# A change to a kernel

A Trainium2 kernel in Tile. Each change is traced through the code before it is run; then its result is given, and at the end why.

## The inputs

From the reference program:

~~~python
D_MODEL = 1024
BATCH = 1
SEQ = 128
DEPTH = 2
DEC_BATCH = 1
DEC_SEQ = 512
PAST_LEN = 128
GRID_W = 64
POS_BASE = 10000.0
EPS = 1e-6
N_MOD = 9
D_FF = 2816
N_HEADS_A = 16
HEAD_DIM_A = 64
D_INNER_A = N_HEADS_A * HEAD_DIM_A
N_GROUPS_A = 2
D_STATE = 128
CONV_A = 5
SSD_CHUNK = 128
D_XBC = D_INNER_A + 2 * N_GROUPS_A * D_STATE
POOL_WINDOWS = (2, 4, 8, 16)
N_POOL_GROUPS = len(POOL_WINDOWS)
POOL_GROUP_DIM = 128
D_POOL = N_POOL_GROUPS * POOL_GROUP_DIM
D_IN_EVEN = D_INNER_A + D_XBC + 2 * N_HEADS_A + D_POOL
D_OUT_EVEN = D_INNER_A + D_POOL
N_HEADS_C = 8
MLP_CHUNK = 128
D_C = 1024
HEAD_DIM_C = D_C // N_HEADS_C
D_D = 1024
CONV_D = 31
D_IN_ODD = 2 * D_C + 2 * D_D
D_OUT_ODD = D_C + D_D
N_EVEN = (DEPTH + 1) // 2
N_ODD = DEPTH // 2
kernel_name = 'hybrid_ssd_pool_gmlp_conformer_diffusion_step'
_first_inputs = setup_inputs
_narrow_inputs = setup_inputs
~~~

The reference program's inputs, by name, type and shape:

~~~text
x_prompt: float32 [1, 128, 1024]
x_sample: float32 [1, 512, 1024]
c: float32 [1, 1024]
state_ssd: float32 [1, 1, 2, 16, 64, 128]
c_ctx: float32 [1024]
w_mod: float32 [2, 1024, 9216]
b_mod: float32 [2, 9216]
norm_g: float32 [2, 3, 1024]
ffn_w_gate: float32 [2, 2, 1024, 2816]
ffn_w_up: float32 [2, 2, 1024, 2816]
ffn_w_down: float32 [2, 2, 2816, 1024]
ev_w_in: float32 [1, 1024, 3104]
ev_conv_w: float32 [1, 5, 1536]
ev_conv_b: float32 [1, 1536]
ev_dt_bias: float32 [1, 2, 16]
ev_a_log: float32 [1, 2, 16]
ev_d_skip: float32 [1, 16]
ev_ssd_norm_g: float32 [1, 1024]
ev_pool_w: float32 [1, 4, 128, 128]
ev_pool_scale: float32 [1, 512]
ev_w_out: float32 [1, 1536, 1024]
od_w_in: float32 [1, 1024, 4096]
od_v_ln_g: float32 [1, 1024]
od_v_ln_b: float32 [1, 1024]
od_sp_w: float32 [1, 8, 128, 128]
od_sp_b: float32 [1, 8, 128]
od_dw_w: float32 [1, 31, 1024]
od_dw_b: float32 [1, 1024]
od_cn_g: float32 [1, 1024]
od_cn_b: float32 [1, 1024]
od_w_out: float32 [1, 2048, 1024]
final_norm_g: float32 [1024]
~~~

## The kernel

This version passes the check below. Parts that the changes do not touch are left out, as marked.

~~~python
from contextlib import ExitStack
import numpy as np
import concourse.bass as bass
import concourse.bacc as bacc
import concourse.tile as tile
from concourse import mybir
from concourse.bass_utils import run_bass_kernel_spmd
F32 = mybir.dt.float32
F32R = mybir.dt.float32r
AF = mybir.ActivationFunctionType
ALU = mybir.AluOpType
PSUM = bass.MemoryType.PSUM
P = 128
D = 1024
KC = 8
T = 640
TH = 320
NP_TOK = 128
NCH = 5
DFF = 2816
NJ = 22
DEPTH = 2
# ... lines 23 to 28 stand in the diff
CONV_A = 5
CONV_D = 31
A, B = 0, 1
SL = (slice(0, TH), slice(TH, T))
SEGS = (((0, 128, 1), (128, 320, 0)), ((320, 640, 0),))
CV = {}
_o = 0
for _n, _w in (("b_mod", 2 * 72), ("norm_g", 2 * 3 * 8), ("final_g", 8), ("ev_cw", 5 * 12), ("ev_cb", 12),
               ("ssd_g", 8), ("pool_s", 4), ("dskip", 8), ("dw_w", 31 * 8), ("dw_b", 8), ("cn_g", 8),
               ("cn_b", 8), ("vln_g", 8), ("vln_b", 8)):
    CV[_n] = _o
    _o += _w
NCV = _o
def build(tc, ap):
    nc = tc.nc
# ... lines 44 to 56 stand in the diff
            return f"{p}_{uid[0]}"
# ... lines 58 to 70 stand in the diff
            return pspool.tile([P, cols], F32, tag="ps", name=nm("ps"))
        cv = cpool.tile([P, NCV], F32, name="cv")
        cst = cpool.tile([P, 3, P], F32, name="cst")
        ident, tri_le, tri_ge = cst[:, 0, :], cst[:, 1, :], cst[:, 2, :]
# ... lines 75 to 77 left out
        mod = cpool.tile([P, DEPTH, NMOD, KC, 2], F32, name="mod")
# ... lines 79 to 81 left out
        def cvc(name, i):
            o = CV[name] + i
            return cv[:, o:o + 1]
# ... lines 85 to 89 left out
        for L in range(DEPTH):
# ... lines 91 to 118 left out
                    add_unit(("ood", m), ap["woo"][m, :, 8 * P:16 * P], 8, 128)
            ffn_units(1)
        loaded = {}
        wpos = [0]
# ... lines 123 to 132 stand in the diff
        def prefetch(i):
            while wpos[0] < len(plan) and wpos[0] <= i:
                load_unit(plan[wpos[0]])
                wpos[0] += 1
        index = {k: i for i, k in enumerate(plan)}
        def W(key):
            prefetch(index[key] + LOOK)
            return loaded[key]
        mst = {}
        def open_mod():
            mst["ctx"] = ExitStack()
            mst["pool"] = mst["ctx"].enter_context(tc.tile_pool(name=nm("modw"), bufs=1, side="right",
                                                                reuse_waits="tile"))
            mst["crow"] = [mst["pool"].tile([P, D], F32, tag=f"crow{i}", name=nm("crow")) for i in range(2)]
            for i, t in enumerate(mst["crow"]):
                nc.scalar.dma_start(out=t, in_=ap["cc"][i].partition_broadcast(P))
# ... lines 149 to 158 stand in the diff
        items = mod_items()
        done = set()
        def mod_item(L, idx, c):
            w = mst["pool"].tile([P, D], F32, tag="wm", name=nm("wm"), bufs=2)
            nc.sync.dma_start(out=w, in_=ap["wm"][L, idx * KC + c])
            for cond in range(2):
                junk = mst["pool"].tile([P, D], mybir.dt.bfloat16, tag="junk", name=nm("junk"), bufs=1)
# ... lines 166 to 170 left out
                V.tensor_scalar(out=m, in0=m, scalar1=1.0, scalar2=cvc("norm_g", (L * 3 + idx // 3) * 8 + c),
                                op0=ALU.add, op1=ALU.mult)
# ... lines 173 to 184 left out
        def mcol(L, idx, c, cond):
            return mod[:, L, idx, c, cond:cond + 1]
        x = [slab() for _ in range(KC)]
        acc = [None, None]
        def stats(H, src):
            sq = tmp()
            S.activation(out=sq, in_=src, func=AF.Square)
            if acc[H] is None:
                acc[H] = sq
            else:
                V.tensor_add(acc[H], acc[H], sq)
        def finish(H):
            ps = psum()
            TE.matmul(ps[:, :TH], lhsT=ones_d, rhs=acc[H], start=True, stop=True)
            rs = tmp()
            S.activation(out=rs, in_=ps[:, :TH], func=AF.Sqrt, bias=eps_t)
            V.reciprocal(rs, rs)
            acc[H] = None
            return rs
# ... lines 204 to 220 stand in the diff
            TE.matmul(ps, lhsT=wl, rhs=xh, start=False, stop=stop)
        def run_units(H, keys, hnh, hnl, kouter=False, mid=None):
            pss = []
            ws = []
            for key in keys:
                ws.append(W(key))
                pss.append(psum())
            def one(i, k):
                wh, wl = ws[i]
                m = units[keys[i]][2]
                mm3(pss[i][:m, :TH], wh[:, k, :], wl[:, k, :], hnh[k][:, SL[H]], hnl[k][:, SL[H]], k == 0, k == 7)
            if kouter:
                for k in range(8):
                    for i in range(len(keys)):
                        one(i, k)
                    if mid and k in mid:
                        mid[k]()
            else:
                for i in range(len(keys)):
                    for k in range(8):
                        one(i, k)
            return pss
# ... lines 243 to 247 left out
        def out_task(H, m, key, sh, sl, L, gidx, last):
            wh, wl = W(key)
            n = len(sh)
            ps = psum()
            for k in range(n):
                mm3(ps[:, :TH], wh[:, k, :], wl[:, k, :], sh[k][:, SL[H]], sl[k][:, SL[H]], k == 0, k == n - 1)
            x_update(H, m, ps, L, gidx)
            if last:
                stats(H, x[m][:, SL[H]])
        def out_phase(keys, sh, sl, L, gidx, last, nxt=None, lag=3):
# ... lines 258 to 263 left out
            for i in range(8 + lag):
                if i < 8:
                    seq.append((A, i))
                if i >= lag:
                    seq.append((B, i - lag))
            ra = None
            for (H, m) in seq:
# ... lines 271 to 279 stand in the diff
            hnh = [None] * KC
# ... lines 281 to 296 stand in the diff
            hh, hl = {}, {}
            def post(H, j, pg, pu):
                if j not in hh:
                    hh[j] = slab(F32R, "p")
                    hl[j] = slab(F32R, "p")
                sg = tmp()
# ... lines 303 to 317 stand in the diff
                        pg, pu = run_units(H, keys[j], hnh, hnl)
                        post(H, j, pg, pu)
                    pump(3 if (L, f) == (0, 0) else 2)
                if gi < len(GROUPS) - 1:
                    need_mod(L, ig)
                    out_phase([("d", L, f, gi, m) for m in range(8)], [hh[j] for j in range(j0, j1)],
                              [hl[j] for j in range(j0, j1)], L, ig, False)
            def last(nxt):
                j0, j1 = GROUPS[-1]
                out_phase([("d", L, f, len(GROUPS) - 1, m) for m in range(8)], [hh[j] for j in range(j0, j1)],
                          [hl[j] for j in range(j0, j1)], L, ig, True, nxt)
            return last
        def c5(t):
            return t.rearrange("p (c t) -> p c t", t=P)
        def psum5():
            return ((psum(), 0, 3), (psum(), 3, 5))
        def ps5_at(ps, c, rows=slice(0, P)):
            t, c0, _ = ps[0] if c < 3 else ps[1]
            return t[rows, (c - c0) * P:(c - c0 + 1) * P]
        def even(prev):
            first = [("ei", "dt"), ("ei", 0), ("ei", 1), ("ei", 2)]
# ... lines 339 to 345 stand in the diff
            def pad_tile(n, zeros):
                t = ph.tile([P, n], F32, tag="s", name=nm("pad"))
                for a, b in zeros:
                    G.memset(t[:, a:b], 0.0)
                return t
            def fill(H, ps, pad, p0, s0):
                o = SL[H].start
# ... lines 353 to 356 left out
            bc = {}
            xs = {}
            z = {}
            def conv_post(H, u, ps):
                if H == A:
                    pads[u] = pad_tile(646, ((0, 2), (130, 132), (644, 646)))
                fill(H, ps, pads[u], 2, 132)
                if H == A:
                    return
                pad = pads.pop(u)
                ci = u + 8 if u < 4 else u - 4
                ac = ph.tile([P, 642], F32, tag="s", name=nm("cacc"))
                V.tensor_scalar(out=ac, in0=pad[:, 0:642], scalar1=cvc("ev_cw", ci), scalar2=cvc("ev_cb", ci),
                                op0=ALU.mult, op1=ALU.add)
                for i in range(1, CONV_A):
                    V.scalar_tensor_tensor(out=ac, in0=pad[:, i:i + 642], scalar=cvc("ev_cw", i * 12 + ci), in1=ac,
                                           op0=ALU.mult, op1=ALU.add)
                o = slab(F32, "p")
                S.activation(out=o[:, 0:128], in_=ac[:, 0:128], func=AF.Silu)
                S.activation(out=o[:, 128:640], in_=ac[:, 130:642], func=AF.Silu)
                if u < 4:
                    bc[u] = o
                else:
                    xs[u - 4] = o
            pooled = {}
            yph, ypl = {}, {}
            def pool_post(H, u, ps):
# ... lines 384 to 391 left out
                lo, hi = 0, 664
                sh = 1
                for step in range(g + 1):
                    nx = ph.tile([P, 664], F32, tag="s", name=nm("pl"))
                    if step == 0:
                        V.tensor_add(nx[:, 1:664], pad[:, 0:663], pad[:, 1:664])
                        lo, hi = 1, 664
                    else:
                        V.tensor_add(nx[:, lo + sh:hi - sh], cur[:, lo:hi - 2 * sh], cur[:, lo + 2 * sh:hi])
                        lo, hi = lo + sh, hi - sh
# ... lines 402 to 409 left out
            def pool_mm(g):
                yph[g] = slab(F32R)
                ypl[g] = slab(F32R)
                for H in (A, B):
                    ps = psum()
                    TE.matmul(ps[:, :TH], lhsT=poolw[:, g, :], rhs=pooled[g][:, SL[H]], start=True, stop=True)
                    t = tmp()
                    S.activation(out=t, in_=ps[:, :TH], func=AF.Copy, scale=cvc("pool_s", g))
                    split(t, yph[g][:, SL[H]], ypl[g][:, SL[H]])
            poolw = big("poolw", [P, 4, P])
            nc.scalar.dma_start(out=poolw, in_=ap["poolw"].rearrange("p (g d) -> p g d", d=P))
            hrow = big("hrow", [P, 2, 32])
            nc.scalar.dma_start(out=hrow, in_=ap["hrow"][0].partition_broadcast(P))
            sel0 = big("sel0", [64, 32])
            nc.scalar.dma_start(out=sel0, in_=ap["sel"])
            sel = big("sel", [64, 32], F32R)
            V.tensor_copy(sel, sel0)
# ... lines 427 to 433 stand in the diff
            wst = big("wst", [P, NCH, 32])
            rows = big("rows", [64, T], F32R)
            def dt_post(H, ps):
                S.copy(dtr[:, SL[H]], ps[:32, :TH])
            def dt_chain():
                ps = psum()
                pv = ps[:, :160].rearrange("p (c h) -> p c h", h=32)
# ... lines 441 to 447 stand in the diff
                V.scalar_tensor_tensor(out=e, in0=v, scalar=-1.0, in1=v, op0=ALU.mult, op1=ALU.max)
                S.activation(out=e, in_=e, func=AF.Exp, scale=-1.0)
                V.tensor_scalar(out=s, in0=e, scalar1=2.0, scalar2=None, op0=ALU.add)
                V.reciprocal(s, s)
                V.tensor_mul(s, s, e)
                V.tensor_mul(s2, s, s)
                V.tensor_scalar(out=q, in0=s2, scalar1=1.0 / 17.0, scalar2=None, op0=ALU.mult)
                for kk in range(7, 0, -1):
                    V.scalar_tensor_tensor(out=q, in0=q, scalar=1.0 / (2 * kk + 1), in1=s2, op0=ALU.add, op1=ALU.mult)
                V.scalar_tensor_tensor(out=q, in0=q, scalar=1.0, in1=s, op0=ALU.add, op1=ALU.mult)
                V.tensor_scalar(out=v, in0=v, scalar1=0.0, scalar2=None, op0=ALU.max)
# ... lines 459 to 465 stand in the diff
                G.memset(ab, 0.0)
                V.tensor_copy(af[:, :, 0:16], a[:, :, 0:16])
                V.tensor_copy(ab[:, :, 16:32], a[:, :, 16:32])
                pc = psum()
                pv = pc[:, :160].rearrange("p (c h) -> p c h", h=32)
                TE.matmul(pc[:, :160], lhsT=tri_le, rhs=af.rearrange("p c h -> p (c h)"), start=True, stop=False)
                TE.matmul(pc[:, :160], lhsT=tri_ge, rhs=ab.rearrange("p c h -> p (c h)"), start=False, stop=True)
                pt = psum()
# ... lines 474 to 485 left out
                for t, c0, c1 in pr:
                    n = (c1 - c0) * P
                    S.copy(rows[0:32, c0 * P:c1 * P], t[0:32, :n])
                    V.tensor_sub(rows[32:64, c0 * P:c1 * P], t[0:32, :n], rows[0:32, c0 * P:c1 * P])
            btok = {}
            sle, sge = {}, {}
            def b_chain(g):
                ps = psum5()
                for c in range(NCH):
                    TE.matmul(ps5_at(ps, c), lhsT=bc[g][:, c * P:(c + 1) * P], rhs=ident, start=True, stop=True)
                btok[g] = slab()
                for t, c0, c1 in ps:
                    S.copy(btok[g][:, c0 * P:c1 * P], t[:, :(c1 - c0) * P])
            def score_chain(g):
                ps = psum5()
                for c in range(NCH):
                    TE.matmul(ps5_at(ps, c), lhsT=bc[g][:, c * P:(c + 1) * P], rhs=bc[2 + g][:, c * P:(c + 1) * P],
                              start=True, stop=True)
                sle[g], sge[g] = slab(), slab()
                for t, c0, c1 in ps:
                    n = c1 - c0
                    for dst, tri in ((sle[g], tri_le), (sge[g], tri_ge)):
                        V.tensor_mul(c5(dst)[:, c0:c1, :], c5(t[:, :n * P]),
                                     tri[:, None, :].to_broadcast([P, n, P]))
            dt_post(A, pa[0])
            for i in range(3):
                conv_post(A, i, pa[1 + i])
            pb = run_units(B, first, hnh, hnl, kouter=True)
# ... lines 514 to 557 stand in the diff
                        TE.matmul(p[:, i * P:(i + 1) * P], lhsT=btok[g][:, c * P:(c + 1) * P],
                                  rhs=xw[:, c * P:(c + 1) * P], start=True, stop=True)
                    pst.append(p)
                fin = ph.tile([P, 2, P], F32, tag="fin", name=nm("fin"), bufs=1)
                for d in range(2):
                    S.copy(fin[:, d, :], pst[d][:, 0:P])
                nc.sync.dma_start(out=ap["ns"][:, :, j * P:(j + 1) * P].rearrange("d n q -> n d q"), in_=fin)
                for i in range(3):
                    for e in range(2):
# ... lines 567 to 637 stand in the diff
                out_phase([("eoa", m) for m in range(8)], yah, yal, 0, 5, True, nxt)
            return last
        def odd(prev):
            first = [("oga", 0), ("ogg", 0), ("oga", 1), ("ogg", 1)]
            hnh, hnl, pa = boundary(first, 1, 4, 3, prev)
# ... lines 643 to 645 left out
            ph = state["pool"]
            def big(name, shape, dt=F32):
                return ph.tile(shape, dt, tag=name, name=nm(name), bufs=1)
# ... lines 649 to 698 left out
            pb = run_units(B, first, hnh, hnl, kouter=True)
# ... lines 700 to 713 left out
            for q in range(2):
                pv = [psum() for _ in range(NCH)]
                for kp in range(4):
                    wh, wl = W(("ov", q, kp))
# ... lines 718 to 750 left out
            for j in range(8):
                us = []
                for H in (A, B):
                    pu, = run_units(H, [("ou", j)], hnh, hnl)
# ... lines 755 to 775 left out
            for H in (A, B):
# ... lines 777 to 785 left out
                rs = finish(H)
                for j in range(8):
                    t = tmp()
                    V.scalar_tensor_tensor(out=t, in0=co[j][:, SL[H]], scalar=cvc("cn_g", j), in1=rs,
                                           op0=ALU.mult, op1=ALU.mult)
                    S.activation(out=t, in_=t, func=AF.Silu, bias=cvc("cn_b", j))
                    split(t, ydh[j][:, SL[H]], ydl[j][:, SL[H]])
# ... lines 793 to 817 stand in the diff
        pv = odd(pv)
        pv = ffn(1, 1, pv)
        def final(H, rs):
            for c in range(KC):
                t = tmp()
                V.scalar_tensor_tensor(out=t, in0=x[c][:, SL[H]], scalar=cvc("final_g", c), in1=rs,
# ... lines 824 to 831 left out
def constants():
# ... lines 833 to 836 left out
    cst = np.concatenate([eye, le, ge], axis=1)
    sel = np.concatenate([np.eye(32, dtype=f), np.eye(32, dtype=f)], axis=0)
# ... lines 839 to 844 left out
    posr = np.ascontiguousarray(rowp.T.reshape(4, P, 8).transpose(1, 0, 2).reshape(P, 32))
    posc = np.ascontiguousarray(colp.T.reshape(4, P, GRID_W).transpose(1, 0, 2).reshape(P, 4 * GRID_W))
    pinv = np.zeros((4, T), f)
    for gi, win in enumerate(POOL_WINDOWS):
        for o, n in ((0, NP_TOK), (NP_TOK, T - NP_TOK)):
            t = np.arange(n)
# ... lines 851 to 857 stand in the diff
    r = {}
    xt = np.concatenate([i["x_prompt"][0], i["x_sample"][0]], axis=0).T
    r["xT"] = c(xt.reshape(KC, P, T).transpose(1, 0, 2))
    for k, n in (("wg", "ffn_w_gate"), ("wu", "ffn_w_up")):
        r[k] = c(i[n].reshape(DEPTH, 2, KC, P, NJ, P).transpose(0, 1, 4, 3, 2, 5).reshape(DEPTH, 2, NJ, P, D))
    r["wd"] = c(i["ffn_w_down"].reshape(DEPTH, 2, NJ, P, KC, P).transpose(0, 1, 4, 3, 2, 5)
# ... lines 864 to 869 left out
    r["wei"] = blocks(np.concatenate([bb, bx, zz, bp], axis=1))
    r["wdt"] = c(bd.reshape(KC, P, 32).transpose(1, 0, 2).reshape(P, 256))
    r["weo"] = blocks(i["ev_w_out"][0])
    w = i["od_w_in"][0]
    r["woi"] = blocks(np.concatenate([w[:, 0:1024], w[:, 2048:4096]], axis=1))
# ... lines 875 to 880 stand in the diff
        chunk_cols(i["ev_conv_w"][0]), chunk_cols(i["ev_conv_b"][0]), chunk_cols(i["ev_ssd_norm_g"][0]),
        chunk_cols(i["ev_pool_scale"][0]), chunk_cols(np.repeat(i["ev_d_skip"][0], 64)),
        chunk_cols(i["od_dw_w"][0]), chunk_cols(i["od_dw_b"][0]), chunk_cols(i["od_cn_g"][0]),
        chunk_cols(i["od_cn_b"][0]), chunk_cols(i["od_v_ln_g"][0]), chunk_cols(i["od_v_ln_b"][0])], axis=1))
    r["hrow"] = c(np.stack([i["ev_dt_bias"][0].reshape(32), i["ev_a_log"][0].reshape(32)], axis=0)[None])
    r["poolw"] = c(i["ev_pool_w"][0].transpose(1, 0, 2).reshape(P, 512))
# ... lines 887 to 904 left out
~~~

## The check

Each version is built for the chip and then run in the instruction-level simulator with its race detector on. The run must end, and the outputs must be finite and agree with the reference within bounds. A version can fail by a data race, a semaphore race, a deadlock, NaN or inf, wrong values, a read of memory that it has not written, or a refusal by the build. The simulator fills memory that was never written with NaN and refuses most reads of bytes that still belong to an earlier tile. Tile gives a tile its slot at its first write; tiles of one tag take their slots in the order in which the code first writes them, while other ready work may be reordered; a deadlock over slots is found when the kernel is built.

## Change 1, to the kernel above

~~~diff
--- before.py
+++ after.py
@@ -23,6 +23,9 @@
 NMOD = 9
 NH = 16
 EPS = 1e-6
+WB = 11
+RB = 3
+PE_TAPS = 4
 GRID_W = 64
 GROUPS = ((0, 8), (8, 15), (15, 22))
 POOL_WINDOWS = (2, 4, 8, 16)
@@ -44,13 +47,13 @@
     V, S, TE, G = nc.vector, nc.scalar, nc.tensor, nc.gpsimd
     ctx = ExitStack()
     with ctx:
-        ctx.enter_context(tc.manual_schedule(engines={mybir.EngineType.PE, mybir.EngineType.SP}))
+        ctx.enter_context(tc.manual_schedule(engines={mybir.EngineType.PE}))
         cpool = ctx.enter_context(tc.tile_pool(name="consts", bufs=1))
         wpool = ctx.enter_context(tc.tile_pool(name="weights", bufs=1))
         spool = ctx.enter_context(tc.tile_pool(name="slabs", bufs=24))
         tpool = ctx.enter_context(tc.tile_pool(name="temps", bufs=8))
         pspool = ctx.enter_context(tc.tile_pool(name="psum", bufs=8, space=PSUM))
-        state = {"pool": None, "ctx": None}
+        state = {"pool": None, "ctx": None, "raw": None}
         uid = [0]
         def nm(p):
             uid[0] += 1
@@ -58,13 +61,15 @@
         def slab(dt=F32, where="s", cols=T):
             pool = spool if where == "s" else state["pool"]
             return pool.tile([P, cols], dt, tag="s", name=nm("slab"))
-        def open_phase(bufs):
+        def open_phase(bufs, raw=False):
             state["ctx"] = ExitStack()
             state["pool"] = state["ctx"].enter_context(tc.tile_pool(name=nm("phase"), bufs=bufs, reuse_waits="tile"))
+            state["raw"] = state["pool"] if raw else None
         def close_phase():
             if state["ctx"] is not None:
                 state["ctx"].close()
                 state["ctx"] = None
+                state["raw"] = None
         def tmp(cols=TH, dt=F32):
             return tpool.tile([P, cols], dt, tag="t", name=nm("tmp"))
         def psum(cols=512):
@@ -123,10 +128,11 @@
         LOOK = 2
         def load_unit(key):
             src, n, m = units[key]
-            raw = wpool.tile([P, n, m], F32, tag="w", name=nm("wr"), bufs=12)
+            rp, rtag, rb = (wpool, "w", WB) if state["raw"] is None else (state["raw"], "raw", RB)
+            raw = rp.tile([P, n, m], F32, tag=rtag, name=nm("wr"), bufs=rb)
             nc.sync.dma_start(out=raw, in_=src.rearrange("p (n m) -> p n m", m=m))
-            hi = wpool.tile([P, n, m], F32R, tag="w", name=nm("wh"), bufs=12)
-            lo = wpool.tile([P, n, m], F32R, tag="w", name=nm("wl"), bufs=12)
+            hi = wpool.tile([P, n, m], F32R, tag="w", name=nm("wh"), bufs=WB)
+            lo = wpool.tile([P, n, m], F32R, tag="w", name=nm("wl"), bufs=WB)
             S.copy(hi, raw)
             V.tensor_sub(lo, raw, hi)
             loaded[key] = (hi, lo)
@@ -149,10 +155,11 @@
                 S.activation(out=t, in_=t, func=AF.Silu)
         def close_mod():
             mst["ctx"].close()
-        open_mod()
         def mod_items():
             for L in range(DEPTH):
                 for idxs in ((0, 1), (2,), (3, 4), (5,), (6, 7), (8,)):
+                    if L == 0 and idxs == (0, 1):
+                        continue
                     for c in range(KC):
                         for idx in idxs:
                             yield L, idx, c
@@ -204,17 +211,16 @@
         def split(src, hi, lo):
             S.copy(hi, src)
             V.tensor_sub(lo, src, hi)
-        def apply_mod(H, rs, L, isc, ish, hnh, hnl):
-            for c in range(KC):
-                t = tmp()
-                o = SL[H].start
-                for (a, b, cond) in SEGS[H]:
-                    V.scalar_tensor_tensor(out=t[:, a - o:b - o], in0=x[c][:, a:b], scalar=mcol(L, isc, c, cond),
-                                           in1=rs[:, a - o:b - o], op0=ALU.mult, op1=ALU.mult)
-                    S.activation(out=hnh[c][:, a:b], in_=t[:, a - o:b - o], func=AF.Identity,
-                                 bias=mcol(L, ish, c, cond))
-                    V.scalar_tensor_tensor(out=hnl[c][:, a:b], in0=t[:, a - o:b - o], scalar=mcol(L, ish, c, cond),
-                                           in1=hnh[c][:, a:b], op0=ALU.add, op1=ALU.subtract)
+        def apply_mod(H, c, rs, L, isc, ish, hnh, hnl):
+            t = tmp()
+            o = SL[H].start
+            for (a, b, cond) in SEGS[H]:
+                V.scalar_tensor_tensor(out=t[:, a - o:b - o], in0=x[c][:, a:b], scalar=mcol(L, isc, c, cond),
+                                       in1=rs[:, a - o:b - o], op0=ALU.mult, op1=ALU.mult)
+                S.activation(out=hnh[c][:, a:b], in_=t[:, a - o:b - o], func=AF.Identity,
+                             bias=mcol(L, ish, c, cond))
+                V.scalar_tensor_tensor(out=hnl[c][:, a:b], in0=t[:, a - o:b - o], scalar=mcol(L, ish, c, cond),
+                                       in1=hnh[c][:, a:b], op0=ALU.add, op1=ALU.subtract)
         def mm3(ps, wh, wl, xh, xl, start, stop):
             TE.matmul(ps, lhsT=wh, rhs=xh, start=start, stop=False)
             TE.matmul(ps, lhsT=wh, rhs=xl, start=False, stop=False)
@@ -271,9 +277,8 @@
                 out_task(H, m, keys[m], sh, sl, L, gidx, True)
                 if H == B and m == 8 - lag:
                     ra = finish(A)
-                    if nxt:
-                        nxt(A, ra)
-            return ra
+            if nxt:
+                nxt(A, ra)
         def boundary(first_keys, L, isc, ish, prev):
             need_mod(L, isc)
             need_mod(L, ish)
@@ -281,16 +286,90 @@
             hnl = [None] * KC
             def nxt(H, rs):
                 if H == A:
+                    prefetch(index[first_keys[-1]])
                     for c in range(KC):
                         hnh[c] = slab(F32R)
                         hnl[c] = slab(F32R)
-                apply_mod(H, rs, L, isc, ish, hnh, hnl)
+                for c in range(KC):
+                    apply_mod(H, c, rs, L, isc, ish, hnh, hnl)
             prev(nxt)
             def mid():
                 nxt(B, finish(B))
             pa = run_units(A, first_keys, hnh, hnl, kouter=True, mid={1: mid})
             close_phase()
             return hnh, hnl, pa
+        def startup(keys):
+            sctx = ExitStack()
+            sp = sctx.enter_context(tc.tile_pool(name="startup", bufs=1, side="right"))
+            ccol = sp.tile([P, 2 * KC], F32, name="ccol")
+            nc.scalar.dma_start(out=ccol, in_=ap["ccol"])
+            posr = sp.tile([P, 4, 8], F32, name="posr")
+            posc = sp.tile([P, 4, 64], F32, name="posc")
+            nc.scalar.dma_start(out=posr, in_=ap["posr"].rearrange("p (c r) -> p c r", r=8))
+            nc.scalar.dma_start(out=posc, in_=ap["posc"].rearrange("p (c r) -> p c r", r=64))
+            nc.scalar.dma_start(out=cv, in_=ap["cvec"])
+            nc.scalar.dma_start(out=cst, in_=ap["cst"].rearrange("p (i t) -> p i t", t=P))
+            msel = sp.tile([P, 2], F32, name="msel")
+            nc.scalar.dma_start(out=msel, in_=ap["msel"])
+            for c in range(KC):
+                nc.sync.dma_start(out=x[c], in_=ap["xT"][:, c, :])
+            wms = []
+            for b in range(4):
+                w = sp.tile([P, KC, 512], F32, name=f"wm0_{b}")
+                nc.sync.dma_start(out=w, in_=ap["wm0"][b].rearrange("p (k m) -> p k m", m=512))
+                wms.append(w)
+                if b == 0:
+                    prefetch(len(keys) - 1)
+            scol = sp.tile([P, KC, 32], F32, name="scol")
+            G.memset(scol, 0.0)
+            S.activation(out=scol[:, :, 0:2], in_=ccol.rearrange("p (k c) -> p k c", c=2), func=AF.Silu)
+            for c in range(KC):
+                v = x[c][:, P:].rearrange("p (r w) -> p r w", w=GRID_W)
+                if c < 4:
+                    V.tensor_add(v, v, posr[:, c, :, None].to_broadcast([P, 8, GRID_W]))
+                else:
+                    V.tensor_add(v, v, posc[:, c - 4:c - 3, :].to_broadcast([P, 8, GRID_W]))
+                for H in (A, B):
+                    stats(H, x[c][:, SL[H]])
+            def block(b):
+                ps = psum()
+                for kk in range(2):
+                    for g in range(4):
+                        k = 4 * kk + g
+                        TE.matmul(ps[32 * g:32 * g + 32, :], lhsT=scol[:, k, :], rhs=wms[b][:, k, :],
+                                  start=(kk == 0), stop=(kk == 1))
+                r = sp.tile([P, 512], F32, tag="r", name=nm("r"), bufs=2)
+                S.copy(r, ps)
+                pt = psum()
+                for q in range(4):
+                    TE.matmul(pt[:, 2 * q:2 * q + 2], lhsT=r[:, q * P:(q + 1) * P], rhs=msel, start=True, stop=True)
+                for q in range(2):
+                    c = 2 * b + q
+                    V.tensor_scalar(out=mod[:, 0, 0, c, :], in0=pt[:, 2 * q:2 * q + 2], scalar1=cvc("b_mod", c),
+                                    scalar2=None, op0=ALU.add)
+                    m = mod[:, 0, 1, c, :]
+                    V.tensor_scalar(out=m, in0=pt[:, 4 + 2 * q:6 + 2 * q], scalar1=cvc("b_mod", KC + c), scalar2=1.0,
+                                    op0=ALU.add, op1=ALU.add)
+                    V.tensor_scalar(out=m, in0=m, scalar1=cvc("norm_g", c), scalar2=None, op0=ALU.mult)
+            rs = {}
+            rs[A] = finish(A)
+            rs[B] = finish(B)
+            hnh = [slab(F32R) for _ in range(KC)]
+            hnl = [slab(F32R) for _ in range(KC)]
+            ws = [W(k) for k in keys]
+            pss = {H: [psum() for _ in keys] for H in (A, B)}
+            for b in range(4):
+                block(b)
+                for c in (2 * b, 2 * b + 1):
+                    for H in (A, B):
+                        apply_mod(H, c, rs[H], 0, 1, 0, hnh, hnl)
+                for c in (2 * b, 2 * b + 1):
+                    for H in (A, B):
+                        for (wh, wl), ps in zip(ws, pss[H]):
+                            mm3(ps[:, :TH], wh[:, c, :], wl[:, c, :], hnh[c][:, SL[H]], hnl[c][:, SL[H]],
+                                c == 0, c == 7)
+            sctx.close()
+            return hnh, hnl, pss
         def ffn(L, f, prev):
             isc, ish, ig = (1, 0, 2) if f == 0 else (7, 6, 8)
             keys = [[("g", L, f, j), ("u", L, f, j)] for j in range(NJ)]
@@ -303,15 +382,25 @@
                 S.activation(out=sg, in_=pg[:, :TH], func=AF.Silu)
                 V.tensor_mul(sg, sg, pu[:, :TH])
                 split(sg, hh[j][:, SL[H]], hl[j][:, SL[H]])
-            hnh, hnl, pa = boundary(keys[0] + keys[1], L, isc, ish, prev)
-            open_phase(16)
-            if (L, f) == (0, 1):
+            if prev is None:
+                hnh, hnl, pss = startup(keys[0] + keys[1][:1])
+                open_phase(16, raw=True)
                 open_mod()
-            post(A, 0, pa[0], pa[1])
-            post(A, 1, pa[2], pa[3])
-            pb = run_units(B, keys[0] + keys[1], hnh, hnl, kouter=True)
-            post(B, 0, pb[0], pb[1])
-            post(B, 1, pb[2], pb[3])
+                for H in (A, B):
+                    post(H, 0, pss[H][0], pss[H][1])
+                for H in (A, B):
+                    pu, = run_units(H, keys[1][1:], hnh, hnl)
+                    post(H, 1, pss[H][2], pu)
+            else:
+                hnh, hnl, pa = boundary(keys[0] + keys[1], L, isc, ish, prev)
+                open_phase(16, raw=True)
+                if (L, f) == (0, 1):
+                    open_mod()
+                post(A, 0, pa[0], pa[1])
+                post(A, 1, pa[2], pa[3])
+                pb = run_units(B, keys[0] + keys[1], hnh, hnl, kouter=True)
+                post(B, 0, pb[0], pb[1])
+                post(B, 1, pb[2], pb[3])
             for gi, (j0, j1) in enumerate(GROUPS):
                 for j in range(max(j0, 2), j1):
                     for H in (A, B):
@@ -339,7 +428,7 @@
             hnh, hnl, pa = boundary(first, 0, 4, 3, prev)
             need_mod(0, 8)
             close_mod()
-            open_phase(25)
+            open_phase(29)
             ph = state["pool"]
             def big(name, shape, dt=F32):
                 return ph.tile(shape, dt, tag=name, name=nm(name), bufs=1)
@@ -427,7 +516,7 @@
             aneg = big("aneg", [P, 32])
             S.activation(out=aneg, in_=hrow[:, 1, :], func=AF.Exp)
             V.tensor_scalar(out=aneg, in0=aneg, scalar1=-1.0, scalar2=None, op0=ALU.mult)
-            dtr = big("dtr", [32, T])
+            dtr = ph.tile([32, T], F32, tag="s", name="dtr")
             dt = big("dt", [P, NCH, 32])
             nfb = big("nfb", [P, NCH, 32])
             dec = big("dec", [P, NCH, 32])
@@ -441,7 +530,7 @@
                 for c in range(NCH):
                     TE.matmul(pv[:, c, :], lhsT=dtr[:, c * P:(c + 1) * P], rhs=ident[:32, :32], start=True, stop=True)
                 def small():
-                    return ph.tile([P, NCH, 32], F32, tag="sm", name=nm("sm"), bufs=6)
+                    return tmp(NCH * 32).rearrange("p (c h) -> p c h", h=32)
                 v, e, s, s2, q = small(), small(), small(), small(), small()
                 bias = hrow[:, 0:1, :].to_broadcast([P, NCH, 32])
                 V.tensor_add(v, pv, bias)
@@ -459,7 +548,7 @@
                 V.scalar_tensor_tensor(out=dt, in0=q, scalar=2.0, in1=v, op0=ALU.mult, op1=ALU.add)
             def cum_chain():
                 def small():
-                    return ph.tile([P, NCH, 32], F32, tag="sm", name=nm("sm"), bufs=6)
+                    return tmp(NCH * 32).rearrange("p (c h) -> p c h", h=32)
                 a, af, ab = small(), small(), small()
                 V.tensor_mul(a, dt, aneg[:, None, :].to_broadcast([P, NCH, 32]))
                 G.memset(af, 0.0)
@@ -514,44 +603,50 @@
             dt_post(B, pb[0])
             for i in range(3):
                 conv_post(B, i, pb[1 + i])
-            side = {3: dt_chain, 5: cum_chain}
-            for u in range(3, 24):
+            eop = [("eop", m) for m in range(8)]
+            side = {3: dt_chain, 5: cum_chain, 7: lambda: b_chain(0), 9: lambda: score_chain(0)}
+            for u in range(3, 12):
                 for H in (A, B):
                     ps, = run_units(H, [("ei", u)], hnh, hnl)
-                    if u < 12:
-                        conv_post(H, u, ps)
-                    elif u >= 20:
-                        pool_post(H, u, ps)
-                    else:
-                        if H == A:
-                            z[u - 12] = slab(F32, "p")
-                        S.activation(out=z[u - 12][:, SL[H]], in_=ps[:, :TH], func=AF.Silu)
+                    conv_post(H, u, ps)
                 if u in side:
                     side[u]()
-            for g in range(4):
-                pool_mm(g)
-            b_chain(0)
-            score_chain(0)
-            eop = [("eop", m) for m in range(8)]
-            eop_tasks = [(H, m) for m in range(8) for H in (A, B)]
-            def pair(j):
+            def z_task(H, j):
+                def f():
+                    ps, = run_units(H, [("ei", 12 + j)], hnh, hnl)
+                    if H == A:
+                        z[j] = slab(F32, "p")
+                    S.activation(out=z[j][:, SL[H]], in_=ps[:, :TH], func=AF.Silu)
+                return f
+            def pool_task(H, g):
+                def f():
+                    ps, = run_units(H, [("ei", 20 + g)], hnh, hnl)
+                    pool_post(H, 20 + g, ps)
+                return f
+            fillers = [z_task(H, j) for j in range(8) for H in (A, B)]
+            fillers += [pool_task(H, g) for g in range(4) for H in (A, B)]
+            def fill_one():
+                if fillers:
+                    fillers.pop(0)()
+            xt, hf, hb, yps = {}, {}, {}, {}
+            def tr_part(j):
+                hf[j], hb[j] = slab(F32, "p"), slab(F32, "p")
+                nc.sync.dma_start(out=hf[j][:, P:2 * P], in_=ap["st"][0, :, j * P:(j + 1) * P])
+                nc.sync.dma_start(out=hb[j][:, 4 * P:5 * P], in_=ap["st"][1, :, j * P:(j + 1) * P])
+                ps = psum5()
+                for c in range(NCH):
+                    TE.matmul(ps5_at(ps, c), lhsT=xs[j][:, c * P:(c + 1) * P], rhs=ident, start=True, stop=True)
+                xt[j] = slab(F32, "p")
+                for t, c0, c1 in ps:
+                    S.copy(xt[j][:, c0 * P:c1 * P], t[:, :(c1 - c0) * P])
+            def st_part(j):
                 g = j // 4
-                hs = slice(2 * j, 2 * j + 2)
-                hf, hb = slab(), slab()
-                nc.sync.dma_start(out=hf[:, P:2 * P], in_=ap["st"][0, :, j * P:(j + 1) * P])
-                nc.sync.dma_start(out=hb[:, 4 * P:5 * P], in_=ap["st"][1, :, j * P:(j + 1) * P])
-                ps = psum5()
-                for c in range(NCH):
-                    TE.matmul(ps5_at(ps, c), lhsT=xs[j][:, c * P:(c + 1) * P], rhs=ident, start=True, stop=True)
-                xt = slab()
-                for t, c0, c1 in ps:
-                    S.copy(xt[:, c0 * P:c1 * P], t[:, :(c1 - c0) * P])
                 pst = []
                 for d, cs in ((0, (0, 1, 2, 3)), (1, (0, 2, 3, 4))):
-                    xw = slab()
+                    xw = slab(F32, "p")
                     w = wst[:, :, 16 * d + 2 * j:16 * d + 2 * j + 2]
                     V.tensor_mul(xw.rearrange("p (c h q) -> p c h q", c=NCH, h=2),
-                                 xt.rearrange("p (c h q) -> p c h q", c=NCH, h=2),
+                                 xt[j].rearrange("p (c h q) -> p c h q", c=NCH, h=2),
                                  w[:, :, :, None].to_broadcast([P, NCH, 2, 64]))
                     p = psum()
                     for i, c in enumerate(cs):
@@ -567,71 +662,98 @@
                         q = slice(e * 64, e * 64 + 64)
                         h = 2 * j + e
                         c = 1 + i
-                        V.scalar_tensor_tensor(out=c5(hf)[:, c + 1, q], in0=c5(hf)[:, c, q], scalar=dec[:, c, h:h + 1],
-                                               in1=c5(pst[0])[:, c, q], op0=ALU.mult, op1=ALU.add)
+                        V.scalar_tensor_tensor(out=c5(hf[j])[:, c + 1, q], in0=c5(hf[j])[:, c, q],
+                                               scalar=dec[:, c, h:h + 1], in1=c5(pst[0])[:, c, q],
+                                               op0=ALU.mult, op1=ALU.add)
                         c = 4 - i
-                        V.scalar_tensor_tensor(out=c5(hb)[:, c - 1, q], in0=c5(hb)[:, c, q],
+                        V.scalar_tensor_tensor(out=c5(hb[j])[:, c - 1, q], in0=c5(hb[j])[:, c, q],
                                                scalar=dec[:, c, 16 + h:17 + h], in1=c5(pst[1])[:, c - 1, q],
                                                op0=ALU.mult, op1=ALU.add)
-                yps = psum5()
-                for e in range(2):
-                    h = 2 * j + e
-                    q = slice(e * 64, e * 64 + 64)
-                    pf, pbk = psum5(), psum5()
-                    for pp, hh in ((pf, h), (pbk, 16 + h)):
-                        for t, c0, c1 in pp:
-                            TE.matmul(t[:, :(c1 - c0) * P], lhsT=sel[:, hh:hh + 1].to_broadcast([64, P]),
-                                      rhs=rows[:, c0 * P:c1 * P], start=True, stop=True)
-                    E = slab(F32, "p")
-                    for c in range(NCH):
-                        S.activation(out=c5(E)[:, c, :], in_=ps5_at(pf, c), func=AF.Identity, bias=nfb[:, c, h:h + 1])
-                    ctf, ctb = slab(F32, "p"), slab(F32, "p")
-                    for ct, pp in ((ctf, pf), (ctb, pbk)):
-                        S.activation(out=ct[:, P:3 * P], in_=pp[0][0][:, P:3 * P], func=AF.Exp)
-                        S.activation(out=ct[:, 3 * P:], in_=pp[1][0][:, :2 * P], func=AF.Exp)
-                        V.tensor_mul(ct[:, P:], ct[:, P:], bc[2 + g][:, P:])
-                    for c in range(NCH):
-                        V.scalar_tensor_tensor(out=c5(E)[:, c, :], in0=ps5_at(pbk, c), scalar=nfb[:, c, 16 + h:17 + h],
-                                               in1=c5(E)[:, c, :], op0=ALU.add, op1=ALU.min)
-                    S.activation(out=E, in_=E, func=AF.Exp)
-                    Gm = slab(F32, "p")
-                    for c in range(NCH):
-                        S.activation(out=c5(Gm)[:, c, :], in_=c5(sge[g])[:, c, :], func=AF.Copy,
-                                     scale=dt[:, c, 16 + h:17 + h])
-                    for c in range(NCH):
-                        V.scalar_tensor_tensor(out=c5(Gm)[:, c, :], in0=c5(sle[g])[:, c, :], scalar=dt[:, c, h:h + 1],
-                                               in1=c5(Gm)[:, c, :], op0=ALU.mult, op1=ALU.add)
-                    V.tensor_mul(Gm, Gm, E)
-                    for c in range(NCH):
-                        o = ps5_at(yps, c, q)
-                        TE.matmul(o, lhsT=c5(xt)[:, c, q], rhs=c5(Gm)[:, c, :], start=True, stop=(c == 0))
-                        if c > 0:
-                            TE.matmul(o, lhsT=c5(hf)[:, c, q], rhs=c5(ctf)[:, c, :], start=False, stop=False)
-                            TE.matmul(o, lhsT=c5(hb)[:, c, q], rhs=c5(ctb)[:, c, :], start=False, stop=True)
-                for t, c0, c1 in yps:
+            heads = {}
+            def head_part(h):
+                g = h // 8
+                pf, pbk = psum5(), psum5()
+                for pp, hh in ((pf, h), (pbk, 16 + h)):
+                    for t, c0, c1 in pp:
+                        TE.matmul(t[:, :(c1 - c0) * P], lhsT=sel[:, hh:hh + 1].to_broadcast([64, P]),
+                                  rhs=rows[:, c0 * P:c1 * P], start=True, stop=True)
+                E = slab(F32, "p")
+                for c in range(NCH):
+                    S.activation(out=c5(E)[:, c, :], in_=ps5_at(pf, c), func=AF.Identity, bias=nfb[:, c, h:h + 1])
+                ctf, ctb = slab(F32, "p"), slab(F32, "p")
+                for ct, pp in ((ctf, pf), (ctb, pbk)):
+                    S.activation(out=ct[:, P:3 * P], in_=pp[0][0][:, P:3 * P], func=AF.Exp)
+                    S.activation(out=ct[:, 3 * P:], in_=pp[1][0][:, :2 * P], func=AF.Exp)
+                for c in range(NCH):
+                    V.scalar_tensor_tensor(out=c5(E)[:, c, :], in0=ps5_at(pbk, c), scalar=nfb[:, c, 16 + h:17 + h],
+                                           in1=c5(E)[:, c, :], op0=ALU.add, op1=ALU.min)
+                S.activation(out=E, in_=E, func=AF.Exp)
+                for ct in (ctf, ctb):
+                    V.tensor_mul(ct[:, P:], ct[:, P:], bc[2 + g][:, P:])
+                Gm = slab(F32, "p")
+                for c in range(NCH):
+                    S.activation(out=c5(Gm)[:, c, :], in_=c5(sge[g])[:, c, :], func=AF.Copy,
+                                 scale=dt[:, c, 16 + h:17 + h])
+                for c in range(NCH):
+                    V.scalar_tensor_tensor(out=c5(Gm)[:, c, :], in0=c5(sle[g])[:, c, :], scalar=dt[:, c, h:h + 1],
+                                           in1=c5(Gm)[:, c, :], op0=ALU.mult, op1=ALU.add)
+                V.tensor_mul(Gm, Gm, E)
+                heads[h] = (Gm, ctf, ctb)
+            def y_part(j):
+                yp = psum5()
+                for c in range(NCH):
+                    for w in range(3 if c > 0 else 1):
+                        for e in range(2):
+                            q = slice(e * 64, e * 64 + 64)
+                            Gm, ctf, ctb = heads[2 * j + e]
+                            l, r = ((xt[j], Gm), (hf[j], ctf), (hb[j], ctb))[w]
+                            TE.matmul(ps5_at(yp, c, q), lhsT=c5(l)[:, c, q], rhs=c5(r)[:, c, :],
+                                      start=(w == 0), stop=(w == 2 or c == 0))
+                for t, c0, c1 in yp:
                     sl = slice(c0 * P, c1 * P)
                     V.scalar_tensor_tensor(out=xs[j][:, sl], in0=xs[j][:, sl], scalar=cvc("dskip", j),
                                            in1=t[:, :(c1 - c0) * P], op0=ALU.mult, op1=ALU.add)
                     V.tensor_mul(z[j][:, sl], z[j][:, sl], xs[j][:, sl])
                 for H in (A, B):
                     stats(H, z[j][:, SL[H]])
+            tr_part(0)
+            fill_one()
+            st_part(0)
+            head_part(0)
+            fill_one()
             for j in range(8):
-                if j == 4:
+                head_part(2 * j + 1)
+                if j == 2:
                     b_chain(1)
+                if j == 3:
                     score_chain(1)
-                pair(j)
-                for _ in range(4 if j < 4 else 0):
-                    H, m = eop_tasks.pop(0)
-                    out_task(H, m, eop[m], [yph[g] for g in range(4)], [ypl[g] for g in range(4)], 0, 5, False)
+                fill_one()
+                if j < 7:
+                    tr_part(j + 1)
+                fill_one()
+                if j < 7:
+                    st_part(j + 1)
+                    head_part(2 * j + 2)
+                y_part(j)
+            while len(fillers) > 2:
+                fill_one()
+            rs_y = [finish(A), finish(B)]
+            for g in range(3):
+                pool_mm(g)
+            while fillers:
+                fill_one()
+            pool_mm(3)
+            eop_tasks = [(H, m) for m in range(8) for H in (A, B)]
+            for H, m in eop_tasks:
+                out_task(H, m, eop[m], [yph[g] for g in range(4)], [ypl[g] for g in range(4)], 0, 5, False)
             yah, yal = [], []
             for j in range(8):
-                yah.append(slab(F32R))
-                yal.append(slab(F32R))
+                yah.append(slab(F32R, "p"))
+                yal.append(slab(F32R, "p"))
             for H in (A, B):
-                rs = finish(H)
                 for j in range(8):
                     t = tmp()
-                    V.scalar_tensor_tensor(out=t, in0=z[j][:, SL[H]], scalar=cvc("ssd_g", j), in1=rs,
+                    V.scalar_tensor_tensor(out=t, in0=z[j][:, SL[H]], scalar=cvc("ssd_g", j), in1=rs_y[H],
                                            op0=ALU.mult, op1=ALU.mult)
                     split(t, yah[j][:, SL[H]], yal[j][:, SL[H]])
             def last(nxt):
@@ -793,25 +915,7 @@
             def last(nxt):
                 out_phase([("ood", m) for m in range(8)], ydh, ydl, 1, 5, True, nxt)
             return last
-        nc.scalar.dma_start(out=cv, in_=ap["cvec"])
-        nc.scalar.dma_start(out=cst, in_=ap["cst"].rearrange("p (i t) -> p i t", t=P))
-        posr = tpool.tile([P, 4, 8], F32, tag="t", name="posr")
-        posc = tpool.tile([P, 4, 64], F32, tag="t", name="posc")
-        nc.scalar.dma_start(out=posr, in_=ap["posr"].rearrange("p (c r) -> p c r", r=8))
-        nc.scalar.dma_start(out=posc, in_=ap["posc"].rearrange("p (c r) -> p c r", r=64))
-        for c in range(KC):
-            nc.scalar.dma_start(out=x[c], in_=ap["xT"][:, c, :])
-        def start(nxt):
-            for c in range(KC):
-                v = x[c][:, P:].rearrange("p (r w) -> p r w", w=GRID_W)
-                if c < 4:
-                    V.tensor_add(v, v, posr[:, c, :, None].to_broadcast([P, 8, GRID_W]))
-                else:
-                    V.tensor_add(v, v, posc[:, c - 4:c - 3, :].to_broadcast([P, 8, GRID_W]))
-                for H in (A, B):
-                    stats(H, x[c][:, SL[H]])
-            nxt(A, finish(A))
-        pv = ffn(0, 0, start)
+        pv = ffn(0, 0, None)
         pv = even(pv)
         pv = ffn(0, 1, pv)
         pv = ffn(1, 0, pv)
@@ -851,7 +955,11 @@
             lo = np.clip(t - win // 2, 0, n)
             hi = np.clip(t - win // 2 + win, 0, n)
             pinv[gi, o:o + n] = f(1.0) / (hi - lo).astype(f)
-    return dict(cst=cst, sel=sel, posr=posr, posc=posc, pinv=pinv)
+    msel = np.zeros((P, 2), f)
+    for g in range(4):
+        msel[32 * g, 0] = 1.0
+        msel[32 * g + 1, 1] = 1.0
+    return dict(cst=cst, sel=sel, msel=msel, posr=posr, posc=posc, pinv=pinv)
 def layout(i):
     i = {k: np.asarray(v) for k, v in i.items()}
     c = np.ascontiguousarray
@@ -875,6 +983,8 @@
     r["wov"] = c(w[:, 1024:2048].reshape(4, 2, P, 2, 512).transpose(3, 0, 2, 1, 4).reshape(2, 4, P, 1024))
     r["woo"] = blocks(i["od_w_out"][0])
     r["wm"] = c(i["w_mod"].transpose(0, 2, 1).reshape(DEPTH, 72, P, D))
+    r["wm0"] = c(i["w_mod"][0, :, 0:2048].reshape(KC, P, 2, 4, 256).transpose(3, 1, 0, 2, 4).reshape(4, P, KC * 512))
+    r["ccol"] = c(np.stack([i["c"][0], i["c_ctx"]], axis=1).reshape(KC, P, 2).transpose(1, 0, 2).reshape(P, 2 * KC))
     r["cc"] = c(np.stack([i["c"][0], i["c_ctx"]], axis=0))
     r["cvec"] = c(np.concatenate([
         chunk_cols(i["b_mod"]), chunk_cols(i["norm_g"]), chunk_cols(i["final_norm_g"]),
~~~

### Trace

1. The hunks, in order.
- Constants `WB = 11`, `RB = 3`, `PE_TAPS` (unused in the printed lines).
- `manual_schedule` drops SP; `state["raw"]` is added, set by `open_phase`, cleared by `close_phase`.
- `load_unit`: tag "w" goes from 12 to 11 slots; inside ffn phases `raw` moves to phase tag "raw", 3 slots.
- The first `open_mod()` is removed; items (0,0) and (0,1) leave `mod_items`.
- `apply_mod` works per chunk; `nxt(A, ra)` moves after the `out_phase` loop; `nxt` prefetches its first keys.
- New `startup`: pool "startup", `wms`, `scol`, `msel`, column-tiled matmuls, PSUM tag "ps", writes to `mod[:, 0, 0:2]`.
- `ffn` gets a `prev is None` branch.
- `even`: 29 phase slots; `dtr` goes to tag "s", `small` to tag "t"; `pair` is split into parts; z and pool units become fillers; `yah`/`yal` move to the phase pool.
- The old start block is removed; the host adds `msel`, `wm0`, `ccol`.

2. Does `need_mod` still expect items (0,0), (0,1)? The `prev is None` branch skips `boundary`, the caller for `isc`, `ish`. `need_mod(L, ig)` asks for idx 2 after `open_mod()`. The bodies of `pump` and `need_mod` are left out.

3. `startup` layout. `wm0[b][p, k, i*256 + q*128 + r]` is `w_mod[0, k*128+p, i*1024 + b*256 + q*128 + r]`. So `r` columns 0:256 hold idx 0 for chunks 2b and 2b+1, and 256:512 hold idx 1. `pt[:, 2q:2q+2]` goes to `mod[:,0,0,c]` and `pt[:, 4+2q:6+2q]` to `mod[:,0,1,c]`, which matches. The biases are `b_mod` c and 8+c. `ccol[p, 2k+cond]` follows the stacking order of `cc`. `scol` is memset, then columns 0:2 are written; `msel` sums rows 32g+cond over g. The value is (sum + bias + 1) × `norm_g`, the form of `mod_item`.

4. Written-bits in `block`. Trip kk=0 writes quadrants 0 to 3 with k=0..3 and `start=True`; kk=1 adds k=4..7. The Trainium skill, PSUM — Partial Sum Buffer, states that a first matmul clears bits only over the bank and the quadrants it writes. Group g=1 therefore leaves the bits of g=0 set. All 128×512 elements are written before `S.copy(r, ps)`. The `pt` matmuls each start and stop alone, and clearing touches bits, not data. An output at partition 96 is one of the starts 0/32/64/96 that the Trainium skill, TensorE: Matmul & The Clock Gate, lists.

5. PSUM slots in `startup`. `pss` is six tiles, first written after `block(0)`; `block` needs two more, which makes 8 of 8. For b=1..3, `ps` is freed by `S.copy` and `pt` by the `tensor_scalar` reads, none of which needs later PE work. After `startup`, `post(H, 0, ...)` frees four banks before `pu`.

6. SBUF in `startup`. `wms` is 4×16 KiB and `r` 4 KiB; with weights 11×4 KiB, slabs 24×2560 B and temps about 10 KiB this is near 190 KiB. `sctx.close()` precedes `open_phase(16)` and `open_mod()`. In `even`, four more slots add about 10 KiB, while `dtr`, "sm" and one weight slot return about 10 KiB. The full totals need `big` tiles that are left out.

7. Tag "w" in `startup`. `state["raw"]` is None. `prefetch(2)` loads three units; `W` of index 0, 1, 2 with `LOOK = 2` loads units 3 and 4. Five hi/lo pairs are 10 slots, plus one `raw` is 11. Unit 4: with 8 held, raw takes the 9th, hi the 10th, lo the 11th. Exactly full, and no wait on PE.

8. Tag "w" at a four-key boundary. `run_units` calls `W` for four keys i..i+3 and prefetches to i+5: six pairs, 12 tiles against 11 slots. Units i..i+4 hold 10 slots until the B pass.
- `boundary` calls `run_units(A, ...)` before `close_phase()`. Where the previous phase is an ffn, raw uses tag "raw"; hi(i+5) takes slot 11 and `V.tensor_sub(lo, raw, hi)` waits.
- From `even` into `ffn(0,1)` raw is in "w": raw(i+5) takes slot 11 and `S.copy(hi, raw)` waits.
- A slot frees only when `run_units(B, keys[0] + keys[1], ...)` has read unit i.

9. Does the B pass need the stalled instruction? It needs `hnh`/`hnl` for B from `mid`, on V and S. Those engines are not in `manual_schedule`, so ready work of other tags can pass the stalled write. It needs four PSUM banks, and `pa` holds the other four. The original had the same stall with 12 slots: five pairs, raw, hi, then lo waiting. So the stall by itself is survivable when the next phase does not depend on it.

10. The new dependency. In the ffn-to-`even` boundary raw(i+5) is a tile of the ffn phase pool, and its last reader is the stalled `tensor_sub`. `close_phase()` then closes that pool and `open_phase(29)` opens over the same space. With `reuse_waits="tile"`, only new tiles on those bytes must wait for raw(i+5). Does the B pass need any?
- `pa` is dt, 0, 1, 2 and `pb` needs four banks. The `ps` of `finish(B)` is freed early, so four banks are free without `dt_post(A)` or `conv_post(A)`.
- PE order is `run_units(A)`, then `run_units(B, first, ...)` with no printed PE work between. `hnh`, `hnl` are in `spool`.
- So B runs, frees unit i, lo(i+5) is written and raw is released. The same holds for ffn(0,1) to ffn(1,0), where `post(A)` is not needed for `pb`. The cycle does not form on the printed lines.

11. `y_part`. For chunk c the order is w=0 e=0, e=1, then w=1, w=2. e=0 writes partitions 0:64 and e=1 64:128, different quadrants, so the second `start` leaves the first group's bits. Chunk c finishes before chunk c+1 starts in that bank. `hf` chunk 0 is unread because `range(3 if c > 0 else 1)`.

12. Order of producers. `y_part(j)` reads `z[j]`, from fillers 2j and 2j+1. Two fillers run before the loop and two per trip, so 2j+4 are done by `y_part(j)`. After trip 7, 18 of 24 are done; four more complete pools g=0..2, and the last two give g=3 before `pool_mm(3)`. `b_chain(1)` at j=2 precedes `st_part(4)` at j=3; `score_chain(1)` at j=3 precedes `head_part(8)` in that trip.

13. Phase slots in `even`, trip j before `y_part(j)`: `bc` up to 4, `xs` 8−j, `z` j+2, three heads 9, E 1, two sets of xt/hf/hb 6, and `xw` read before `head_part(2j+2)`. That is 30 while all `bc` are live, so the releases matter: `bc[0]` ends at `score_chain(0)`, giving 29, and E's of earlier heads are freed. Trip 0: 3+8+2+6+9+1 = 29, exactly the pool. After j=3 `bc[1]`, `bc[2]` are gone, leaving room for pads and `pooled`. At the end, z 8 plus `yah`/`yal` 16 is 24.

14. Tag "t". `acc` holds two across the SSD loop, then `rs_y` two. `dt_chain` needs five of 8 while `acc` is empty.

15. Weighing. No printed line shows a certain fault. Three counts are exactly full: PSUM 8, "w" 11, phase 29. The riskiest new access is the interleaved accumulation in `y_part`, closed by `q = slice(e * 64, e * 64 + 64)`. A slot deadlock remains the likeliest failure, yet the version should pass.

Verdict before the run: it passes the check (chance of passing: 62 in 100).

### Result

The version deadlocked.

~~~text
DeadlockException: Deadlock detected!
Tile slab_838_5730 (needed by I-5731, InstTensorCopy from kernel.py::587) is waiting for a slot of tag 's' of pool 'slabs' (bufs=24); all of that tag's slots are held by slab_1_81, slab_2_82, slab_3_83, slab_4_84, slab_5_85, slab_6_86, slab_715_4907, slab_716_4908, slab_717_4909, slab_718_4910, slab_719_4911, slab_720_4912, slab_721_4913, slab_722_4914, slab_723_4915, slab_724_4916, slab_725_4917, slab_726_4918, slab_727_4919, slab_728_4920, slab_729_4921, slab_730_4922, slab_7_87, slab_8_88.
Tile wh_983_6669 (needed by I-6671, InstTensorCopy from kernel.py::136) is waiting for a slot of tag 'w' of pool 'weights' (bufs=11); all of that tag's slots are held by wh_860_5892, wh_868_5964, wh_881_6050, wh_908_6219, wh_944_6438, wl_861_5893, wl_869_5965, wl_882_6051, wl_909_6220, wl_945_6439, wr_982_6667.
If the tiles on a line above must be live at the same time, raise bufs= for their tag or give some of them another tag.
  line 1008, in kernel: with tile.TileContext(nc) as tc:
~~~

## Trying a fix

Tag 's' of 'slabs' has 24 slots: slab_1 to slab_8 are `x`, slab_715 to slab_730 are `hnh`/`hnl`. The new fillers read those 16 until the last `("ei", 23)` unit, yet `b_chain(0)` now runs before them; slab_838 is likely `btok[0]`. `st_part(0)` needs it on PE ahead of the fillers: a cycle. The 'weights' line follows from stopped PE. `sle`/`sge`, and `yph`/`ypl` for g=0..2, take 'slabs' slots equally early, so all must leave that pool. In the phase pool three more live tiles give 32 against 29 at `head_part(2)`. Running `y_part(j)` before `head_part(2 * j + 2)`, and `b_chain(1)` at j=3, caps it at 29 without more SBUF and keeps the fillers interleaved.

~~~diff
--- before.py
+++ after.py
@@ -498,6 +498,6 @@
                 pooled[g] = inv
             def pool_mm(g):
-                yph[g] = slab(F32R)
-                ypl[g] = slab(F32R)
+                yph[g] = slab(F32R, "p")
+                ypl[g] = slab(F32R, "p")
                 for H in (A, B):
                     ps = psum()
@@ -583,5 +583,5 @@
                 for c in range(NCH):
                     TE.matmul(ps5_at(ps, c), lhsT=bc[g][:, c * P:(c + 1) * P], rhs=ident, start=True, stop=True)
-                btok[g] = slab()
+                btok[g] = slab(F32, "p")
                 for t, c0, c1 in ps:
                     S.copy(btok[g][:, c0 * P:c1 * P], t[:, :(c1 - c0) * P])
@@ -591,5 +591,5 @@
                     TE.matmul(ps5_at(ps, c), lhsT=bc[g][:, c * P:(c + 1) * P], rhs=bc[2 + g][:, c * P:(c + 1) * P],
                               start=True, stop=True)
-                sle[g], sge[g] = slab(), slab()
+                sle[g], sge[g] = slab(F32, "p"), slab(F32, "p")
                 for t, c0, c1 in ps:
                     n = c1 - c0
@@ -724,7 +724,6 @@
             for j in range(8):
                 head_part(2 * j + 1)
-                if j == 2:
+                if j == 3:
                     b_chain(1)
-                if j == 3:
                     score_chain(1)
                 fill_one()
@@ -734,6 +733,7 @@
                 if j < 7:
                     st_part(j + 1)
+                y_part(j)
+                if j < 7:
                     head_part(2 * j + 2)
-                y_part(j)
             while len(fillers) > 2:
                 fill_one()
~~~

No 'slabs' tile is then first written between the boundary and the last filler. At `st_part(1)` the phase pool holds bc 3, xs 8, z 2, two sets 6, heads 6, btok/sle/sge 3 and xw 1: exactly 29. Trip 3 stays lower, and yph/ypl arrive when xs and the heads are gone. A long-lived tag-'s' tile in left-out lines would break the count, and later boundaries with 11 weight slots are untried; SBUF totals do not change. Chance of passing: 72 in 100.

The patched version passed the check.

The run confirms the repair as a whole; no hunk was tested alone, and the patched version was not run on a chip. The patch cures the fault but adds order. `yph`/`ypl` are wrongly covered by "so all must leave that pool": six `pool_mm` matmuls and the last two fillers fit eight banks. "32 against 29" is a code-order count: `y_part(0)` reads nothing of `head_part(2)`, so by the printed code the slabs of `head_part(2)` can wait for it. The patch gives up that lookahead.

## Why change 1 failed

The rule comes from the code and the message: a slot returns only after its tile's last reader, and PE, under `manual_schedule`, cannot run a later reader past a matmul that waits. The message puts the waiting tile at line 587, which by the patch's line numbers is the `S.copy` into `btok[g]`, and `btok[0]` is the first such tile. `st_part(0)` reads it and stands ahead of 23 of the 24 fillers. In the earlier kernel `b_chain(0)` followed the whole `range(3, 24)` loop, when `hnh`/`hnl` had no reader left.

On a chip. The build stops while the instructions are being ordered, so no program exists and nothing reaches a chip.

The trace in hindsight. No step counted live tiles of pool 'slabs'. Step 1 listed "z and pool units become fillers" but missed `7: lambda: b_chain(0), 9: lambda: score_chain(0)`. Step 10 noted "`hnh`, `hnl` are in `spool`" and stopped there. Step 12 checked that "`b_chain(1)` at j=2 precedes `st_part(4)`" as data order only and never asked where `btok` gets its slot. Step 15's "No printed line shows a certain fault" is therefore false, and so is its conclusion that the version should pass.

The sum of 29 in step 13 holds as a count in code order, but it is not the least that the build needs. It includes the slabs of `head_part(2j+2)`, which `y_part(j)` does not read, so they can wait for it. The patched version adds `btok`, `sle` and `sge` to the same 29 slots and builds, with those slabs placed after `y_part(j)`.

To carry over. When a change moves an allocation earlier or defers the last readers of long-lived tiles, recount the live tiles of every tag involved at the new point, including those of unchanged helpers that take a default pool. If the tag is full, check whether the reader that frees a slot stands behind a consumer of the waiting tile on a manually ordered engine.
